# A change to a kernel

A Trainium2 kernel in raw Bass. Each change is traced through the code before it is run; then its result is given, and at the end why.

## The inputs

From the reference program:

~~~python
D_MODEL = 1024
BATCH = 1
SEQ = 1024
DEPTH = 1
HEAD_DIM = 64
N_HEADS = 8
N_KV_HEADS = 2
GQA_GROUP = N_HEADS // N_KV_HEADS
WINDOW = 128
BLOCK = 128
ROT_DIM = HEAD_DIM // 4
ROPE_THETA = 500000.0
ATTN_WIDTH = N_HEADS * HEAD_DIM
KV_WIDTH = N_KV_HEADS * HEAD_DIM
CHUNK = 128
G_GROUPS = 8
G_GROUP_DIM = 64
G_WIDTH = G_GROUPS * G_GROUP_DIM
Q_END = ATTN_WIDTH
K_END = Q_END + KV_WIDTH
V_END = K_END + KV_WIDTH
Z_END = V_END + 2 * G_WIDTH
GA_END = Z_END + D_MODEL
IN_COLS = GA_END + D_MODEL
N_GROUPS = 4
EXPERTS_PER_GROUP = 8
N_EXPERTS = N_GROUPS * EXPERTS_PER_GROUP
TOP_K = 2
D_EXPERT = 512
EPS = 1e-5
NEG_INF = -1e30
kernel_name = "hybrid_swa_sink_chunked_gmlp_hier_moe"
_drawn_inputs = setup_inputs
def setup_inputs(seed: int = 0) -> dict:
    key = jax.random.key(seed)
    ks = jax.random.split(key, 24)
    n = lambda k, shape, scale: jax.random.normal(k, shape, jnp.float32) * scale
    return {
        "x": n(ks[0], (BATCH, SEQ, D_MODEL), 1.0),
        "norm1_g": 1.0 + n(ks[1], (DEPTH, D_MODEL), 0.05),
        "w_in": n(ks[2], (DEPTH, D_MODEL, IN_COLS), D_MODEL ** -0.5),
        "attn_sinks": n(ks[3], (DEPTH, N_HEADS), 1.0),
        "gmlp_ln_g": 1.0 + n(ks[4], (DEPTH, G_WIDTH), 0.05),
        "gmlp_ln_b": n(ks[5], (DEPTH, G_WIDTH), 0.05),
        "gmlp_ws": n(ks[6], (DEPTH, G_GROUPS, CHUNK, CHUNK), CHUNK ** -0.5),
        "gmlp_bs": 1.0 + n(ks[7], (DEPTH, G_GROUPS, CHUNK), 0.1),
        "w_attn_branch": n(ks[8], (DEPTH, ATTN_WIDTH, D_MODEL), ATTN_WIDTH ** -0.5),
        "w_gmlp_branch": n(ks[9], (DEPTH, G_WIDTH, D_MODEL), G_WIDTH ** -0.5),
        "w_out": n(ks[10], (DEPTH, D_MODEL, D_MODEL), D_MODEL ** -0.5),
        "norm2_g": 1.0 + n(ks[11], (DEPTH, D_MODEL), 0.05),
        "router_group_w": n(ks[12], (DEPTH, D_MODEL, N_GROUPS), D_MODEL ** -0.5),
        "router_group_b": n(ks[13], (DEPTH, N_GROUPS), 0.01),
        "router_expert_w": n(ks[14], (DEPTH, D_MODEL, N_EXPERTS), D_MODEL ** -0.5),
        "router_expert_b": n(ks[15], (DEPTH, N_EXPERTS), 0.01),
        "expert_w_gate": n(ks[16], (DEPTH, N_EXPERTS, D_MODEL, D_EXPERT), D_MODEL ** -0.5),
        "expert_w_up": n(ks[17], (DEPTH, N_EXPERTS, D_MODEL, D_EXPERT), D_MODEL ** -0.5),
        "expert_w_down": n(ks[18], (DEPTH, N_EXPERTS, D_EXPERT, D_MODEL), D_EXPERT ** -0.5),
        "final_norm_g": 1.0 + n(ks[19], (D_MODEL,), 0.05),
    }
def setup_inputs(seed=0):
    import zlib
    import numpy as np
    out = dict(_drawn_inputs(seed))
    spreads = {}
    factors = {'attn_sinks': 6.922, 'router_group_b': 5.232, 'router_expert_b': 4.779}
    for name, (base, spread) in spreads.items():
        noise = np.random.default_rng([zlib.crc32(name.encode()), seed]).standard_normal(out[name].shape)
        drawn = base * np.exp(spread * noise) if base else spread * noise
        out[name] = __import__('jax').numpy.asarray(drawn.astype(out[name].dtype))
    for name, factor in factors.items():
        out[name] = (out[name] * factor).astype(out[name].dtype)
    return out
~~~

## The kernel

This version passes the check below. Parts that the changes do not touch are left out, as marked.

~~~python
from contextlib import ExitStack
import numpy as np
import concourse.bass as bass
from concourse import mybir
F32 = mybir.dt.float32
F32R = mybir.dt.float32r
BF16 = mybir.dt.bfloat16
I32 = mybir.dt.int32
ACT = mybir.ActivationFunctionType
ALU = mybir.AluOpType
AX_X = mybir.AxisListType.X
P = 128
SEQ = 1024
D = 1024
KT = D // P
TILES = SEQ // P
HEADS, KV_HEADS, HD = 8, 2, 64
PAIRS = HEADS // KV_HEADS
ROT = HD // 4
QKV = HEADS * HD + 2 * KV_HEADS * HD
GW = 512
GROUPS = 8
Z_U0 = QKV
Z_V0 = Z_U0 + GW
GA0 = Z_V0 + GW
GG0 = GA0 + D
IN_COLS = GG0 + D
# ... lines 28 to 31 left out
NEG = -1e30
HALF = 512
# ... lines 34 to 40 stand in the diff
LOGITS = GPAD + NE
FAR = 4096
SLAB_A, SLAB_B, SLAB_C0, SLAB_C1, SLAB_E0, SLAB_E1, SLAB_O, SLAB_X = 0, 3, 7, 10, 13, 16, 19, 23
# ... lines 44 to 46 left out
C_ID, C_SLOT, C_TRI, C_COS, C_SIN = 0, 128, 256, 384, 512
C_GROUP, C_IOTA32, C_P, C_TILE, C_J = 640, 672, 704, 705, 713
C_END = C_J + MAX_OVER + 1
M_CAUSAL = 5 * 256
M_END = M_CAUSAL + 128
def constants():
    c = np.zeros((P, C_END), np.float32)
    p = np.arange(P)
    c[:, C_ID:C_ID + P] = np.eye(P)
    c[:, C_SLOT:C_SLOT + P] = p[None] + 1
    c[:, C_TRI:C_TRI + P] = p[:, None] < p[None]
# ... lines 58 to 69 left out
    before = np.where(p[:, None] < p[None], 0, NEG)
# ... lines 71 to 76 left out
def wait(eng, sem, count):
    if type(count) is int and count <= 0:
        return
    eng.wait_ge(sem, count)
def wait_apart(eng, sem, count, carrier, more=()):
    for s, c in [(sem, count), *more]:
        wait(eng, s, c)
    if type(count) is not int:
        carrier()
# ... lines 86 to 99 left out
def build(nc, x, norm1_g, w_in, attn_sinks, gmlp_ln_g, gmlp_ln_b, gmlp_ws, gmlp_bs, w_attn_branch,
          w_gmlp_branch, w_out, norm2_g, router_group_w, router_group_b, router_expert_w,
          router_expert_b, expert_w_gate, expert_w_up, expert_w_down, final_norm_g, consts, masks,
          out, debug):
    def scratch(name, cols):
        if name in debug:
            return debug[name]
        return nc.dram_tensor(name, (SEQ, cols), F32, kind="Internal").ap()
    qkv_d = scratch("qkv_d", QKV)
# ... lines 109 to 111 left out
    am_d = scratch("am_d", D)
    mixed_d = scratch("mixed_d", D)
    h2_d = scratch("h2_d", D)
    acc_d = scratch("acc_d", D)
    x_rows = x[0]
    out_rows = out[0]
    win = w_in[0].rearrange("(k p) n -> p k n", p=P)
# ... lines 119 to 125 stand in the diff
    for c0, branch in ((GA0, wab), (GG0, wgb)):
        for c in range(2):
            lo, hi = c * HALF, (c + 1) * HALF
            slabs += [win[:, 0:4, c0 + lo:c0 + hi], win[:, 4:8, c0 + lo:c0 + hi], branch[:, :, lo:hi]]
    for h in range(2):
        for c in range(2):
            slabs.append(wo[:, 4 * h:4 * h + 4, c * HALF:(c + 1) * HALF])
    assert len(slabs) == SLAB_X
    with ExitStack() as ctx:
# ... lines 135 to 138 left out
        def sem(name):
            return ctx.enter_context(nc.semaphore(name))
# ... lines 141 to 143 left out
        sth = sb("sth", [P, KT, P], F32R)
        stl = sb("stl", [P, KT, P], F32R)
# ... lines 146 to 149 left out
        con = sb("con", [P, C_END])
        maskb = sb("maskb", [P, 5, 256], BF16)
        identb = sb("identb", [P, P], BF16)
        trib = sb("trib", [P, P], BF16)
# ... lines 154 to 166 left out
        mhalf = sb("mhalf", [P, 1])
        epsc = sb("epsc", [P, 1])
# ... lines 169 to 171 left out
        rstd = sb("rstd", [P, TILES])
        hrstd = sb("hrstd", [P, TILES])
# ... lines 174 to 179 left out
        pA = [ps("pA0", [P, 2, HALF]), ps("pA1", [P, 2, HALF])]
# ... lines 181 to 216 left out
        gf = area(late, 3072, D)
        e_hot = area(late, 4096, 512).bitcast(BF16).rearrange("p (i s) -> p i s", i=TILES)
        route = area(late, 5792, ITEMS * TILES * 5 // 2).bitcast(BF16).rearrange("p (m i c) -> p m i c", m=ITEMS, i=TILES)
        pos = area(late, 4608, ITEMS, TILES)
        junk = area(late, 5280, 512).bitcast(BF16)
# ... lines 222 to 234 left out
        wts = area(late, 7344, 4)
        mone = area(late, 7348, 1)
# ... lines 237 to 243 stand in the diff
        e_grow = sb("e_grow", [P, 1], I32)
        e_srow = sb("e_srow", [P, 1], I32)
# ... lines 246 to 249 left out
        over_n = sb("over_n", [P, 1], I32)
        o_sel = area(late, 7552, NE)
# ... lines 252 to 259 stand in the diff
            "x_turned", "xgt_done", "sq_done", "eps_done", "rstd_done"))
        tile_done, act_evac, dve_evac, rope_done = (sem(n) for n in ("tile_done", "act_evac", "dve_evac", "rope_done"))
        qkv_out = [sem("qkv_out0"), sem("qkv_out1")]
        qkv_in = [sem("qkv_in0"), sem("qkv_in1")]
        qk_turned, qT_done, kT_done, s_done, nmax_done, exp_done, p_turned, pT_done, pv_done, o_done = (sem(n) for n in (
            "qk_turned", "qT_done", "kT_done", "s_done", "nmax_done", "exp_done", "p_turned", "pT_done", "pv_done", "o_done"))
        sink_arg, sink_exp, zv_done, zv_read, hrstd_done = (sem(n) for n in (
            "sink_arg", "sink_exp", "zv_done", "zv_read", "hrstd_done"))
        z_out = [sem("z_out0"), sem("z_out1")]
        ao_out = [sem("ao_out0"), sem("ao_out1")]
        src_in = [sem("src_in0"), sem("src_in1")]
        z_in = [sem("z_in0"), sem("z_in1")]
        am_in = [sem("am_in0"), sem("am_in1")]
        g_out = [sem("g_out0"), sem("g_out1")]
        gate_out = [sem("gate_out0"), sem("gate_out1")]
        src_turned, hi_src, lo_src = (sem(n) for n in ("src_turned", "hi_src", "lo_src"))
        gelu_done, ln_stat, ln_eps, ln_rstd, ln_done, mix_done, g_done = (sem(n) for n in (
            "gelu_done", "ln_stat", "ln_eps", "ln_rstd", "ln_done", "mix_done", "g_done"))
        mix_in = [sem("mix_in0"), sem("mix_in1")]
        ox_in = [sem("ox_in0"), sem("ox_in1")]
        mix_turned, x2_done, sq2_done, eps2_done, rstd2_done, h2_done, h2_turned, h2T_done, log_done, log_read = (sem(n) for n in (
            "mix_turned", "x2_done", "sq2_done", "eps2_done", "rstd2_done", "h2_done", "h2_turned", "h2T_done", "log_done", "log_read"))
        acc_out, h2_out = sem("acc_out"), sem("h2_out")
        route_set, top_done, exps_done, ranks_done, pos_done, w_step, w_done, over_listed = (sem(n) for n in (
            "route_set", "top_done", "exps_done", "ranks_done", "pos_done", "w_step", "w_done", "over_listed"))
        pos_copied, hot_done, tab_done, tab_read, row_copied, xs_in, xs_turned, hi_xs, lo_xs = (sem(n) for n in (
            "pos_copied", "hot_done", "tab_done", "tab_read", "row_copied", "xs_in", "xs_turned", "hi_xs", "lo_xs"))
# ... lines 287 to 293 stand in the diff
        def expert_slab(e, j):
            if type(e) is int and e == 0:
# ... lines 296 to 324 left out
        def split_hi(act, base, times=0):
            slot, uses, _ = raw_slot(base, times)
            wait(act, raw_in[slot], uses * 16)
            wait(act, slab_free, base + times * 6 - SPLIT_SLOTS + 1)
            nc.scalar.activation(whi[:, base % SPLIT_SLOTS, :], raw_slots[slot], ACT.Copy).then_inc(hi_conv, 1)
        def split_lo(dve, base, times=0):
            slot, uses, _ = raw_slot(base, times)
            wait(dve, raw_in[slot], uses * 16)
# ... lines 333 to 336 left out
        def slab_ready(pe, base, times=0):
            wait(pe, hi_conv, base + times * 6 + 1)
            wait(pe, lo_conv, base + times * 6 + 1)
        def product(out_ap, hi, lo, base, col, width, k, k_slab, first, last):
            s = base % SPLIT_SLOTS
            at = k_slab * width[0] + col
            wh, wl = whi[:, s, at:at + width[1]], wlo[:, s, at:at + width[1]]
            nc.tensor.matmul(out_ap, hi[:, k, :], wh, start=first, stop=False)
            nc.tensor.matmul(out_ap, hi[:, k, :], wl, start=False, stop=False)
            return nc.tensor.matmul(out_ap, lo[:, k, :], wh, start=False, stop=last)
        block = ctx.enter_context(nc.Block())
        @block.sync
        def _(sp):
            def load(src, base, times=0):
# ... lines 351 to 353 left out
                dst = raw_slots[slot].rearrange("p (k n) -> p k n", n=src.shape[-1])
                sp.dma_start(dst, src).then_inc(raw_in[slot], 16)
# ... lines 356 to 358 left out
            def load_slabs(*numbers):
                for n in numbers:
                    if n < SLAB_X:
                        load(slabs[n], n)
                    else:
                        e, j = (0, n - SLAB_X) if n < SLAB_X + 4 else (1, n - SLAB_X - 4)
                        load(expert((expert_w_gate, expert_w_up)[j // 2], e, j % 2), n)
# ... lines 366 to 373 stand in the diff
                sp.dma_start(b_qkv[:, u, :], qkv_d[rows(t), :]).then_inc(qkv_in[u], 16)
            def stage_a(pair, u, first, last):
# ... lines 376 to 382 left out
            def prepare_b():
                load_slabs(6, 7)
# ... lines 385 to 388 left out
            load_slabs(8)
# ... lines 390 to 398 left out
            def load_sum(c_stage, t, u, pair):
                wait(sp, gate_out[u], 64 * (c_stage - 2) + 16 * pair + 16)
                col = (c_stage - 2) * HALF
                sp.dma_start(c_z[u][:, 0:HALF], am_d[rows(t), col:col + HALF]).then_inc(am_in[u], 16)
# ... lines 403 to 423 left out
            for c_stage in range(4):
# ... lines 425 to 427 left out
                def stage_c(pair, u, first, last):
# ... lines 429 to 444 left out
                    sp.dma_start(dst_d[rows(t), col:col + HALF], c_out[:, u, :]).then_inc(gate_out[u], 16)
# ... lines 446 to 459 left out
            def stage_o(pair, u, first, last):
# ... lines 461 to 465 left out
                sp.dma_start(acc_d[rows(t), :], o_x2).then_inc(acc_out, 16)
# ... lines 467 to 470 left out
            over_tiles(sp, stage_o, before_last=lambda: load_slabs(25, 26))
            sp.wait_ge(acc_out, 16 * TILES)
            load_slabs(27)
# ... lines 474 to 484 left out
            with sp.Fori(0, MAX_OVER) as item:
                with sp.If(n_over > item):
                    e = sp.value_load(over_ei[0:1, bass.ds(item, 1)], min_val=0, max_val=NE - 1)
# ... lines 488 to 507 stand in the diff
            pool.dma_start(bs[:], gmlp_bs).then_inc(small_in, 16)
            pool.dma_start(sinks[:], attn_sinks.broadcast_to([P, HEADS])).then_inc(small_in, 16)
            pool.dma_start(router_w[:, :, 0:N_GRP], router_group_w[0].rearrange("(k p) n -> p k n", p=P)).then_inc(small_in, 16)
            pool.dma_start(router_w[:, :, GPAD:], router_expert_w[0].rearrange("(k p) n -> p k n", p=P)).then_inc(small_in, 16)
            pool.dma_start(router_b[:, 0:N_GRP], router_group_b.broadcast_to([P, N_GRP])).then_inc(small_in, 16)
            pool.dma_start(router_b[:, GPAD:], router_expert_b.broadcast_to([P, NE])).then_inc(small_in, 16)
            def inverse_root(src, eps_sem, eps_count, dst, done):
                nc.gpsimd.tensor_tensor(src, src, epsc[:], ALU.add).then_inc(eps_sem, 1)
                wait(pool, eps_sem, eps_count)
                nc.gpsimd.tensor_tensor(dst, src, mhalf[:], ALU.pow).then_inc(done, 1)
            def stage_a(pair, u, first, last):
                t = 2 * pair + u
                wait_apart(pool, sq_done, t + 1, carry(0))
# ... lines 521 to 526 stand in the diff
                causal = m_in[:, M_CAUSAL:M_END].unsqueeze(1).broadcast_to([P, GROUPS, P])
                nc.gpsimd.tensor_tensor(wsT[:], wsT[:], causal, ALU.mult).then_inc(setup_done, 1)
            over_tiles(pool, stage_a, before_last=set_up)
            pool.wait_ge(ws_turned, 1)
            for n, v in enumerate((gmlp_ln_g, gmlp_ln_b)):
                pool.dma_start(chan[:, n, :], v.broadcast_to([P, GW])).then_inc(chan_in, 16)
            def ln_root(pair, u, first, last):
                t = 2 * pair + u
                wait_apart(pool, ln_stat, t + 1, carry(0))
                inverse_root(lnmv[:, u, 1:2], ln_eps, t + 1, lnrs[:, u:u + 1], ln_rstd)
            over_tiles(pool, ln_root)
            pool.wait_ge(ln_done, TILES)
            pool.dma_start(chan[:].rearrange("p a n -> p (a n)"), norm2_g.broadcast_to([P, D])).then_inc(g2_in, 16)
            pool.wait_ge(dve_evac, 4 * TILES)
            nc.gpsimd.memset(mone, -1.0).then_inc(w_done, 2)
            nc.gpsimd.tensor_copy(route[:, 0:NE, :, 0], con[:, C_P:C_P + 1].unsqueeze(2).broadcast_to([P, NE, TILES]))
            nc.gpsimd.tensor_copy(route[:, 0:NE, :, 1], con[:, C_TILE:C_TILE + TILES].unsqueeze(1).broadcast_to([P, NE, TILES]))
            def weights(t, u):
                G = nc.gpsimd
                wait_apart(pool, exps_done, t + 1, carry(7))
# ... lines 547 to 558 left out
                G.tensor_tensor(wq[:, 2, :], wq[:, 0, :], wq[:, 1, :], ALU.add)
# ... lines 560 to 573 left out
            def norm2_root(pair, u, first, last):
                t = 2 * pair + u
                wait_apart(pool, sq2_done, t + 1, carry(0))
                inverse_root(meansq[:, u:u + 1], eps2_done, t + 1, rstd2[:, u:u + 1], rstd2_done)
                if not (type(t) is int and t < 2):
                    weights(t - 2, u)
# ... lines 580 to 590 stand in the diff
            def gather(m):
                wait_apart(pool, tab_read, m + 1, carry(3))
                nc.gpsimd.tensor_copy(e_grow[:], e_row[:, bass.ds(m, 1)]).then_inc(row_copied, 1)
                wait_apart(pool, row_copied, m + 1, carry(4), [(xs_turned, m)])
                nc.gpsimd.indirect_dma_start(
                    out=e_xs, out_offset=None, in_=h2_d,
                    in_offset=bass.IndirectOffsetOnAxis(ap=e_grow[:, 0:1], axis=0),
                    bounds_check=SEQ - 1, oob_is_err=False).then_inc(xs_in, 16)
            def scatter(m):
                wait_apart(pool, y_out, 16 * m, carry(5))
                nc.gpsimd.tensor_copy(e_srow[:], e_row[:, bass.ds(m, 1)]).then_inc(srow_copied, 1)
                wait_apart(pool, srow_copied, m + 1, carry(6), [(y_done, m + 1)])
                nc.gpsimd.indirect_dma_start(
                    out=acc_d, out_offset=bass.IndirectOffsetOnAxis(ap=e_srow[:, 0:1], axis=0),
                    in_=e_y, in_offset=None, bounds_check=SEQ - 1, oob_is_err=False,
                    compute_op=ALU.add).then_inc(y_out, 16)
            pool.wait_ge(pos_done, 1)
# ... lines 608 to 615 stand in the diff
                    one_hot(e + 2)
                if not fixed or 2 <= e <= NE + 1:
# ... lines 618 to 628 left out
            with pool.Fori(0, MAX_OVER) as item:
                with pool.If(n_over > item):
                    one_hot(item + NE, [(over_pos, item + 1)])
                    gather(item + NE)
                    scatter(item + NE)
                    pool.drain()
                    wait_apart(pool, y_out, (item + NE + 1) * 16, carry(0))
# ... lines 636 to 652 stand in the diff
                wait(act, half_free, n - 1)
                nc.scalar.activation(sth[:, 4 * h:4 * h + 4, :], xgt[:, 4 * h:4 * h + 4, rows(t_next)], ACT.Copy).then_inc(hi_half, 1)
            def square_a(t, u, pair):
# ... lines 656 to 658 left out
                nc.scalar.activation(a_junk, a_x[:, u, :], ACT.Square, scale=D ** -0.5,
                                     accum_out=meansq[:, u:u + 1]).then_inc(sq_done, 1)
# ... lines 661 to 667 left out
            def stage_a(pair, u, first, last):
# ... lines 669 to 677 left out
                scale = rstd[:, bass.ds(t, 1)]
                nc.scalar.activation(a_qkv[:, u, 0:512].rearrange("p (j m d) -> p m j d", m=2, d=HD),
                                     pA[u][:, 0, :].rearrange("p (m j d) -> p m j d", m=2, d=HD), ACT.Copy, scale=scale)
                nc.scalar.activation(a_qkv[:, u, 512:QKV], pA[u][:, 1, 0:256], ACT.Copy, scale=scale).then_inc(act_evac, 1)
# ... lines 682 to 687 left out
            def stage_b(pair, u, first, last):
# ... lines 689 to 715 left out
                scale = rstd[:, bass.ds(t, 1)]
                nc.scalar.activation(b_z[:, 1, :], pA[0][:, 0, :], ACT.Copy, scale=scale).then_inc(zv_read, 1)
                stage_half(1, t_next, half_no(1, t + 1, 1), 1)
                act.drain()
                wait_apart(act, half_free, half_no(1, t, 1) + 1, carry)
                nc.scalar.activation(b_z[:, 0, :], pA[0][:, 1, :], ACT.Copy, scale=scale).then_inc(act_evac, 1)
            over_tiles(act, stage_b, [lambda: split_hi(act, 7)], lambda: split_hi(act, 8))
            for c_stage in range(4):
# ... lines 724 to 731 left out
                def stage_c(pair, u, first, last):
# ... lines 733 to 746 left out
                    nc.scalar.activation(c_out[:, u, :], pA[u][:, 0, :], ACT.Tanh, scale=hrstd[:, bass.ds(t, 1)]).then_inc(act_evac, 1)
                n0 = (SLAB_C0, SLAB_C1, SLAB_E0, SLAB_E1)[c_stage] + 3
                over_tiles(act, stage_c, [lambda n=n: split_hi(act, n) for n in (n0, n0 + 1)], lambda: split_hi(act, n0 + 2))
            def stage_mix(t, h):
                wait(act, mix_turned, 2 * t + h + 1)
                wait(act, half_free, half_no(6, t, h) - 1)
                nc.scalar.activation(sth[:, 4 * h:4 * h + 4, :].rearrange("p k t -> p (k t)"), pX[:, h, :], ACT.Copy, scale=0.5).then_inc(hi_half, 1)
# ... lines 754 to 761 left out
            def router_exps(t, u):
                act.drain()
                wait(act, top_done, t + 1)
                wait(act, w_done, t + 1)
                nc.scalar.activation(gexp, lg[:, u, 0:N_GRP], ACT.Exp, bias=ntop[:, u, 0:1], accum_out=gsum[:, u])
                nc.scalar.activation(ex[:, u], e8[:, u, 1:2], ACT.Exp, bias=ntop[:, u, 1:2]).then_inc(exps_done, 1)
            def stage_o(pair, u, first, last):
# ... lines 769 to 771 left out
                if not first:
# ... lines 773 to 778 left out
                nc.scalar.activation(junk, o_x2, ACT.Square, scale=D ** -0.5, accum_out=meansq[:, u:u + 1]).then_inc(sq2_done, 1)
                if not (type(t) is int and t < 2):
# ... lines 781 to 788 stand in the diff
            def stage_xs(m, item=None):
                wait(act, xs_turned, m + 1)
                wait(act, slab_free, before(up_count, m, item))
                nc.scalar.copy(sth[:, 0:4, :].rearrange("p k t -> p (k t)"), pX[:, 0, :])
                nc.scalar.copy(sth[:, 4:8, :].rearrange("p k t -> p (k t)"), pX[:, 1, :]).then_inc(hi_xs, 1)
            def silu(m, item=None):
                wait(act, slab_free, gate_count(m, item))
                wait(act, hid_done, m)
                nc.scalar.activation(e_sil, pA[0][:, 0, :], ACT.Silu).then_inc(sil_done, 1)
# ... lines 798 to 801 left out
            def scaled_y(m, item=None):
                wait(act, slab_free, down_count(m, item))
                wait(act, y_out, 16 * m)
                nc.scalar.activation(e_y, pA[1][:, :, :].rearrange("p a n -> p (a n)"), ACT.Copy,
                                     scale=e_ws[:, bass.ds(m, 1)]).then_inc(y_done, 1)
# ... lines 807 to 835 left out
            with act.Fori(0, MAX_OVER) as item:
                with act.If(n_over > item):
                    stage_xs(item + NE, item)
                    for j in range(6):
                        split_hi(act, *over_slab(item, j))
                    silu(item + NE, item)
# ... lines 842 to 850 stand in the diff
            V.memset(epsc[:], EPS)
            V.memset(mhalf[:], -0.5).then_inc(mh_set, 1)
            V.memset(onesb[:], 1.0)
# ... lines 854 to 862 stand in the diff
                                g1[:].unsqueeze(2).broadcast_to([P, KT, P]), ALU.mult).then_inc(xgt_done, 1)
            def stage_half(t_next, n, h):
                wait(dve, hi_half, n + 1)
                wait(dve, half_free, n - 1)
                V.tensor_sub(stl[:, 4 * h:4 * h + 4, :], xgt[:, 4 * h:4 * h + 4, rows(t_next)],
                             sth[:, 4 * h:4 * h + 4, :].bitcast(F32)).then_inc(lo_half, 1)
            dve.wait_ge(g1_in, 16)
# ... lines 870 to 876 left out
            def stage_a(pair, u, first, last):
# ... lines 878 to 885 left out
                prod = a_rot[:, 0, :].rearrange("p (h d) -> p h d", d=ROT)
# ... lines 887 to 892 stand in the diff
                V.tensor_tensor(turn[:, :, 8:16], heads[:, :, 0:8], table(C_SIN, 8, 8), ALU.mult)
                dve.drain()
                V.tensor_tensor(heads[:, :, 0:ROT], prod, turn, ALU.add).then_inc(rope_done, 1)
            over_tiles(dve, stage_a, [lambda: split_lo(dve, 3), lambda: split_lo(dve, 4)], lambda: split_lo(dve, 5))
            dve.wait_ge(small_in, 16 * 6)
            V.tensor_scalar(nsinks[:], sinks[:], -1.0, None, ALU.mult)
            dve.wait_ge(rstd_done, TILES)
            V.tensor_scalar(hrstd[:], rstd[:], 0.5, None, ALU.mult).then_inc(hrstd_done, 1)
            V.memset(b_kT, 0.0)
            dve.drain()
            def stage_b(pair, u, first, last):
# ... lines 904 to 906 left out
                V.tensor_copy(b_v[:, u, :], b_qkv[:, u, 640:QKV])
# ... lines 908 to 910 left out
                V.tensor_copy(lnst[:, 0:1], mhalf[:]).then_inc(kT_done, 1)
# ... lines 912 to 935 left out
                V.tensor_tensor(sinke[:], sinks[:], nmax[:], ALU.add).then_inc(sink_arg, 1)
# ... lines 937 to 951 left out
            for c_stage in range(4):
# ... lines 953 to 960 left out
                def ln_apply(t, u):
# ... lines 962 to 967 left out
                    V.tensor_tensor(v, v, chan[:, 1, :], ALU.add).then_inc(ln_done, 1)
                if gmlp:
                    dve.wait_ge(chan_in, 32)
# ... lines 971 to 1017 left out
            dve.wait_ge(g2_in, 16)
# ... lines 1019 to 1022 left out
            def keep_logits(t, u):
                wait(dve, log_done, t + 1)
                wait(dve, w_done, t + 1)
                V.tensor_tensor(lg[:, u, :], p6[:, 0:LOGITS], router_b[:], ALU.add).then_inc(log_read, 1)
# ... lines 1027 to 1045 left out
            def stage_o(pair, u, first, last):
# ... lines 1047 to 1053 left out
                V.tensor_tensor(o_x2, pA[u][:, :, :].rearrange("p a n -> p (a n)"), o_x[:, u, :], ALU.add).then_inc(x2_done, 1)
                if not first:
# ... lines 1056 to 1063 left out
                if not first:
# ... lines 1065 to 1070 left out
            V.tensor_copy(e_tab[:], mhalf[:].broadcast_to([P, 5])).then_inc(route_set, 1)
            dve.wait_ge(ranks_done, 1)
            V.tensor_copy(count, p6[:, TILES * NE:(TILES + 1) * NE])
# ... lines 1074 to 1082 stand in the diff
                for n in range(1, TILES):
                    then(V.scalar_tensor_tensor(out=over, in0=count, scalar=n * P + 0.5, in1=over, op0=ALU.is_gt, op1=ALU.add))
                then(V.tensor_copy(ends, over))
                for n in (1, 2, 4, 8, 16):
                    then(V.tensor_copy(other, ends))
                    then(V.tensor_tensor(ends[:, n:NE], other[:, n:NE], other[:, 0:NE - n], ALU.add))
                then(V.tensor_copy(over_n[:], ends[:, NE - 1:NE]))
                ends_bc = ends.unsqueeze(1).broadcast_to([P, MAX_OVER + 1, NE])
                numbers = con[:, C_J:C_J + MAX_OVER + 1]
                then(V.tensor_tensor(passed, ends_bc, numbers.unsqueeze(2).broadcast_to([P, MAX_OVER + 1, NE]), ALU.is_le))
                then(V.tensor_reduce(over_e[:], passed, AX_X, ALU.add))
# ... lines 1094 to 1097 left out
                V.tensor_scalar(over_shift[:], over_shift[:], 1.0, float(P), ALU.add, ALU.mult).then_inc(over_listed, 1)
            def tables(m):
                wait(dve, tab_done, m + 1)
                V.tensor_copy(e_tab[:], p7[:, 0:5])
                dve.drain()
                V.scalar_tensor_tensor(out=e_row[:, bass.ds(m, 1)], in0=e_tab[:, 0:1], scalar=float(FAR), in1=e_tab[:, 1:2],
                                       op0=ALU.add, op1=ALU.add)
                V.tensor_reduce(e_ws[:, bass.ds(m, 1)], e_tab[:, 2:5], AX_X, ALU.add)
                dve.drain()
                V.tensor_copy(e_tab[:, 0:1], mhalf[:]).then_inc(tab_read, 1)
            def stage_xs(m, item=None):
                wait(dve, hi_xs, m + 1)
                V.tensor_sub(stl[:, :, :].rearrange("p k t -> p (k t)"), pX[:, :, :].rearrange("p a n -> p (a n)"),
                             sth[:, :, :].rearrange("p k t -> p (k t)").bitcast(F32)).then_inc(lo_xs, 1)
            def hidden(m, item=None):
# ... lines 1113 to 1115 left out
                V.tensor_tensor(e_hid, e_sil, pA[0][:, 1, :], ALU.mult).then_inc(hid_done, 1)
            def stage_hid(m, item=None):
                wait(dve, hi_hid, m + 1)
# ... lines 1119 to 1129 stand in the diff
                if not fixed or 1 <= e < NE - 1:
                    split_lo(dve, *expert_slab(e + 1, 0))
# ... lines 1132 to 1144 left out
                if not fixed or e + 2 < NE:
                    tables(e + 2)
# ... lines 1147 to 1159 left out
            with dve.Fori(0, MAX_OVER) as item:
                with dve.If(n_over > item):
                    then(V.tensor_scalar(o_sel[:], con[:, C_IOTA32:C_IOTA32 + NE], over_e[:, bass.ds(item, 1)], None, ALU.is_equal))
                    V.tensor_tensor(picked, route[:, 0:NE, :, :].rearrange("p e i c -> p (i c) e"),
                                    o_sel[:].unsqueeze(1).broadcast_to([P, TILES * 5, NE]), ALU.mult)
                    then(V.tensor_tensor(ppicked, pos[:, 0:NE, :].rearrange("p e i -> p i e"),
                                         o_sel[:].unsqueeze(1).broadcast_to([P, TILES, NE]), ALU.mult))
                    V.tensor_reduce(small[:, 0:TILES * 5], picked, AX_X, ALU.add)
                    then(V.tensor_reduce(small[:, TILES * 5:TILES * 6], ppicked, AX_X, ALU.add))
                    V.tensor_copy(route[:, bass.ds(item + NE, 1), :, :].rearrange("p a i c -> p (a i c)"),
                                  small[:, 0:TILES * 5])
                    then(V.tensor_scalar(pos[:, bass.ds(item + NE, 1), :].rearrange("p a i -> p (a i)"),
                                         small[:, TILES * 5:TILES * 6],
                                         over_shift[:, bass.ds(item, 1)], None, ALU.subtract))
                    V.tensor_copy(e_tab[:, 0:1], mhalf[:]).then_inc(over_pos, 1)
                    tables(item + NE)
                    stage_xs(item + NE, item)
                    for j in range(6):
                        split_lo(dve, *over_slab(item, j))
                    hidden(item + NE, item)
# ... lines 1180 to 1187 stand in the diff
            T = nc.tensor
            def turn_x(t, u, pair):
                wait(pe, x_in[u], 16 * pair + 16)
                wait(pe, xgt_done, t)
                for k in range(KT):
                    last_ = T.transpose(pX[:, k // 4, (k % 4) * P:(k % 4) * P + P], a_x[:, u, k * P:(k + 1) * P], ident)
                last_.then_inc(x_turned, 1)
# ... lines 1195 to 1215 stand in the diff
                if last:
                    pe.drain().then_inc(slab_free, 2)
            def turn_ws():
                pe.wait_ge(ws_in, 16)
# ... lines 1220 to 1224 left out
            def stage_b(pair, u, first, last):
                t = 2 * pair + u
                if first:
# ... lines 1228 to 1403 left out
            def table(m):
                wait(pe, hot_done, m + 1)
                wait(pe, tab_read, m)
                for i in range(TILES):
                    rhs = route[:, bass.ds(m, 1), i, :].rearrange("p a c -> p (a c)")
                    last_ = T.matmul(p7[:, 0:5], e_hot[:, i, :], rhs, start=(i == 0), stop=(i == TILES - 1))
                last_.then_inc(tab_done, 1)
            def turn_xs(m):
                wait(pe, xs_in, m * 16 + 16)
# ... lines 1413 to 1416 left out
            def gate_or_up(m, c, slab_of):
                for h in range(2):
                    base, times = slab_of(2 * c + h)
                    slab_ready(pe, base, times)
                    for k in range(4 * h, 4 * h + 4):
                        last_ = product(pA[0][:, c, :], sth, stl, base, 0, (HALF, HALF), k, k % 4, k == 0, k == KT - 1)
# ... lines 1423 to 1429 left out
            def down(m, slab_of):
# ... lines 1431 to 1433 left out
                for h in range(2):
                    base, times = slab_of(4 + h)
                    slab_ready(pe, base, times)
                    for k in range(2 * h, 2 * h + 2):
                        for c in range(2):
# ... lines 1439 to 1446 stand in the diff
                    return expert_slab(e, j)
# ... lines 1448 to 1458 left out
                if not fixed or e + 2 < NE:
                    table(e + 2)
# ... lines 1461 to 1505 left out
~~~

## The check

Each version is built for the chip and then run in the instruction-level simulator with its race detector on. The run must end, and the outputs must be finite and agree with the reference within bounds. A version can fail by a data race, a semaphore race, a deadlock, NaN or inf, wrong values, a read of memory that it has not written, or a refusal by the build. The simulator fills memory that was never written with NaN and refuses most reads of bytes that still belong to an earlier tile. The race detector takes semaphore waits and drains, with what follows from them, as order. Queue order serves between TensorE's matmuls and transposes, except in the row-tile case below; on another engine it does not order a compute instruction's write after an earlier compute instruction's read, whatever the distance. It also counts as data races, when nothing orders them, two engines on one PSUM bank and 32-partition quadrant, reads included; two matmuls from different row tiles of one tiling mode into one bank and quadrant; and two Pool instructions in which different Q7 cores both read or both write the same 16 partitions, the cores being counted from each operand's start partition. A wait on an engine's compute instruction covers its earlier compute instructions. Most reads of SBUF or PSUM bytes last written under another tensor's name are refused, padding included.

## Change 1, to the kernel above

~~~diff
--- before.py
+++ after.py
@@ -34,7 +34,6 @@
 SLAB = 2048
 RAW_SLOTS, SPLIT_SLOTS = 3, 6
 MORE_SLOTS = 3
-PARTS = 4
 MAX_OVER = 2 * SEQ // P - 1
 ITEMS = NE + MAX_OVER
 GPAD = 8
@@ -119,7 +118,7 @@
     wab = w_attn_branch[0].rearrange("(k p) n -> p k n", p=P)
     wgb = w_gmlp_branch[0].rearrange("(k p) n -> p k n", p=P)
     wo = w_out[0].rearrange("(k p) n -> p k n", p=P)
-    slabs = [win[:, 0:4, 0:HALF], win[:, 4:8, 0:HALF], win[:, :, HALF:QKV]]
+    slabs = [win[:, 0:4, 0:HALF], win[:, :, HALF:QKV], win[:, 4:8, 0:HALF]]
     for h in range(2):
         for c0 in (Z_V0, Z_U0):
             slabs.append(win[:, 4 * h:4 * h + 4, c0:c0 + HALF])
@@ -237,7 +236,7 @@
         over, ends, other, count = (area(late, 7352 + NE * n, NE) for n in range(4))
         small = area(late, 7480, 64)
         raw_slots = [raw[:, n, :] for n in range(RAW_SLOTS)] + [area(arena, n * SLAB, SLAB) for n in range(MORE_SLOTS)]
-        f_x = [raw_slots[n].rearrange("p (i n) -> p i n", n=D) for n in range(PARTS)]
+        f_x = [raw_slots[t // 2][:, (t % 2) * D:(t % 2 + 1) * D] for t in range(TILES)]
         e_ws = sb("e_ws", [P, ITEMS])
         e_row = sb("e_row", [P, ITEMS], I32)
         e_tab = sb("e_tab", [P, 5])
@@ -252,8 +251,8 @@
         raw_in = [sem(f"raw_in{n}") for n in range(RAW_SLOTS + MORE_SLOTS)]
         hi_conv, lo_conv, slab_free = sem("hi_conv"), sem("lo_conv"), sem("slab_free")
         hi_half, lo_half, half_free = sem("hi_half"), sem("lo_half"), sem("half_free")
-        con_in, g1_in, mask_in, ws_in, small_in, chan_in, g2_in, gf_in = (sem(n) for n in (
-            "con_in", "g1_in", "mask_in", "ws_in", "small_in", "chan_in", "g2_in", "gf_in"))
+        ident_in, con_in, g1_in, mask_in, ws_in, small_in, chan_in, g2_in, gf_in = (sem(n) for n in (
+            "ident_in", "con_in", "g1_in", "mask_in", "ws_in", "small_in", "chan_in", "g2_in", "gf_in"))
         setup_done, ws_turned, ws_copied, mh_set = sem("setup_done"), sem("ws_turned"), sem("ws_copied"), sem("mh_set")
         x_in = [sem("x_in0"), sem("x_in1")]
         x_turned, xgt_done, sq_done, eps_done, rstd_done = (sem(n) for n in (
@@ -287,7 +286,7 @@
         sil_done, hid_done, hid_turned, hi_hid, lo_hid, y_done, srow_copied, y_out = (sem(n) for n in (
             "sil_done", "hid_done", "hid_turned", "hi_hid", "lo_hid", "y_done", "srow_copied", "y_out"))
         over_pos = sem("over_pos")
-        f_in, f_out, moe_done = [sem(f"f_in{n}") for n in range(PARTS)], sem("f_out"), sem("moe_done")
+        f_in, f_out, moe_done = [sem(f"f_in{n}") for n in range(TILES)], sem("f_out"), sem("moe_done")
         f_sq, f_eps, f_rstd, f_norm = sem("f_sq"), sem("f_eps"), sem("f_rstd"), sem("f_norm")
         def half_no(stage, t, h):
             return 16 * stage + 2 * t + h
@@ -366,8 +365,10 @@
             def ahead(t):
                 return not (type(t) is int and t > TILES - 3)
             sp.dma_start(a_x[:, 0, :], x_rows[0:P, :]).then_inc(x_in[0], 16)
-            load_slabs(0, 1, 2)
+            load_slabs(0, 1)
             sp.dma_start(a_x[:, 1, :], x_rows[P:2 * P, :]).then_inc(x_in[1], 16)
+            load_slabs(2)
+            sp.dma_start(con[:, P:], consts[:, P:]).then_inc(con_in, 16)
             load_slabs(3, 4, 5)
             def load_qkv(t, u, count):
                 wait(sp, qkv_out[u], count)
@@ -488,20 +489,18 @@
                     for j in range(6):
                         w = (expert_w_gate, expert_w_up, expert_w_down)[j // 2]
                         load(expert(w, e, j % 2), *over_slab(item, j))
-            two = TILES // PARTS
-            def part_rows(d, n):
-                return d[n * two * P:(n + 1) * two * P, :].rearrange("(i p) n -> p i n", p=P)
             sp.wait_ge(moe_done, 1)
-            for n in range(PARTS):
-                sp.dma_start(f_x[n], part_rows(acc_d, n)).then_inc(f_in[n], 16)
-            for n in range(PARTS):
-                sp.wait_ge(f_norm, (n + 1) * two)
-                sp.dma_start(part_rows(out_rows, n), f_x[n]).then_inc(f_out, 16)
-            sp.wait_ge(f_out, 16 * PARTS)
+            for t in range(TILES):
+                sp.dma_start(f_x[t], acc_d[t * P:(t + 1) * P, :]).then_inc(f_in[t], 16)
+            for t in range(TILES):
+                sp.wait_ge(f_norm, t + 1)
+                sp.dma_start(out_rows[t * P:(t + 1) * P, :], f_x[t]).then_inc(f_out, 16)
+            sp.wait_ge(f_out, 16 * TILES)
         @block.gpsimd
         def _(pool):
             def carry(place):
                 return lambda: nc.gpsimd.tensor_tensor(scrap[:, place:place + 1], mhalf[:], mhalf[:], ALU.add)
+            pool.wait_ge(raw_in[1], 16)
             pool.dma_start(m_in, masks).then_inc(mask_in, 16)
             pool.dma_start(chan[:].rearrange("p a n -> p (a n)").rearrange("p (g q) -> p g q", q=P),
                            gmlp_ws[0].rearrange("g q p -> q g p")).then_inc(ws_in, 16)
@@ -521,6 +520,9 @@
                 inverse_root(meansq[:, u:u + 1], eps_done, t + 1, rstd[:, bass.ds(t, 1)], rstd_done)
             pool.wait_ge(mh_set, 1)
             def set_up():
+                pool.wait_ge(con_in, 16)
+                nc.gpsimd.tensor_copy(identb[:], con[:, C_ID:C_ID + P])
+                nc.gpsimd.tensor_copy(trib[:], con[:, C_TRI:C_TRI + P])
                 pool.wait_ge(mask_in, 16)
                 nc.gpsimd.tensor_copy(maskb[:, :, :].rearrange("p a n -> p (a n)"), m_in[:, 0:M_CAUSAL])
                 pool.wait_ge(ws_copied, 1)
@@ -580,11 +582,10 @@
             over_tiles(pool, norm2_root)
             weights(TILES - 2, 0)
             weights(TILES - 1, 1)
-            pool.dma_start(gf, final_norm_g.rearrange("(a n) -> a n", a=1).broadcast_to([P, D])).then_inc(gf_in, 16)
             def one_hot(m, more=()):
                 wait_apart(pool, tab_done, m, carry(1), more)
                 nc.gpsimd.tensor_copy(e_pos[:], pos[:, bass.ds(m, 1), :].rearrange("p a i -> p (a i)")).then_inc(pos_copied, 1)
-                wait_apart(pool, pos_copied, m, carry(2))
+                wait_apart(pool, pos_copied, m - 1, carry(2))
                 for i in range(TILES):
                     last = nc.gpsimd.tensor_scalar(e_hot[:, i, :], con[:, C_SLOT:C_SLOT + P], e_pos[:, i:i + 1], None, ALU.is_equal)
                 last.then_inc(hot_done, 1)
@@ -608,8 +609,8 @@
             pool.wait_ge(h2_out, 16 * TILES)
             pool.wait_ge(acc_out, 16 * TILES)
             gather(0)
-            one_hot(1)
             gather(1)
+            pool.dma_start(gf, final_norm_g.rearrange("(a n) -> a n", a=1).broadcast_to([P, D])).then_inc(gf_in, 16)
             def step(e):
                 fixed = type(e) is int
                 if not fixed or e + 2 < NE:
@@ -636,17 +637,14 @@
             pool.drain()
             pool.wait_ge(y_out, 16 * NE)
             nc.gpsimd.tensor_tensor(scrap[:, 0:1], mhalf[:], mhalf[:], ALU.add).then_inc(moe_done, 1)
-            for n in range(PARTS):
-                pool.wait_ge(f_sq, 2 * n + 2)
-                cols = slice(2 * n, 2 * n + 2)
-                nc.gpsimd.tensor_tensor(rstd[:, cols], rstd[:, cols], epsc[:].broadcast_to([P, 2]), ALU.add).then_inc(f_eps, 1)
-                pool.wait_ge(f_eps, n + 1)
-                nc.gpsimd.tensor_tensor(hrstd[:, cols], rstd[:, cols], mhalf[:].broadcast_to([P, 2]), ALU.pow).then_inc(f_rstd, 1)
+            for t in range(TILES):
+                pool.wait_ge(f_sq, t + 1)
+                inverse_root(rstd[:, t:t + 1], f_eps, t + 1, hrstd[:, t:t + 1], f_rstd)
         @block.scalar
         def _(act):
             def carry():
                 nc.scalar.activation(scrap_a[:], epsc[:], ACT.Copy)
-            act.dma_start(con[:], consts).then_inc(con_in, 16)
+            act.dma_start(con[:, 0:P], consts[:, 0:P]).then_inc(ident_in, 16)
             act.dma_start(g1[:], norm1_g).then_inc(g1_in, 16)
             act.wait_ge(mh_set, 1)
             def stage_half(stage, t_next, n, h):
@@ -781,8 +779,8 @@
                     router_exps(t - 2, u)
             over_tiles(act, stage_o, [lambda: split_hi(act, 23), lambda: split_hi(act, 24)])
             h2T(TILES - 1)
+            router_exps(TILES - 2, 0)
             split_hi(act, 25)
-            router_exps(TILES - 2, 0)
             router_exps(TILES - 1, 1)
             for n in range(26, 29):
                 split_hi(act, n)
@@ -842,9 +840,9 @@
                     stage_hid(item + NE, item)
                     scaled_y(item + NE, item)
             for t in range(TILES):
-                act.wait_ge(f_in[t // 2], 16)
+                act.wait_ge(f_in[t], 16)
                 wait(act, f_sq, t)
-                nc.scalar.activation(junk, f_x[t // 2][:, t % 2, :], ACT.Square, scale=D ** -0.5, accum_out=rstd[:, t:t + 1]).then_inc(f_sq, 1)
+                nc.scalar.activation(junk, f_x[t], ACT.Square, scale=D ** -0.5, accum_out=rstd[:, t:t + 1]).then_inc(f_sq, 1)
         @block.vector
         def _(dve):
             V = nc.vector
@@ -854,9 +852,6 @@
             V.memset(b_v[:, 1, :], 0.0)
             V.memset(router_w[:, :, N_GRP:GPAD], 0.0)
             V.memset(router_b[:, N_GRP:GPAD], NEG)
-            dve.wait_ge(con_in, 16)
-            V.tensor_copy(identb[:], con[:, C_ID:C_ID + P])
-            V.tensor_copy(trib[:], con[:, C_TRI:C_TRI + P])
             def x_to_sbuf(t):
                 wait(dve, x_turned, t + 1)
                 V.tensor_tensor(xgt[:, :, rows(t)], pX[:, :, :].rearrange("p a (k t) -> p (a k) t", t=P),
@@ -887,6 +882,8 @@
                 turn = a_rot[:, 1, :].rearrange("p (h d) -> p h d", d=ROT)
                 def table(c0, lo, n):
                     return con[:, bass.ds(t * ROT + c0 + lo, n)].unsqueeze(1).broadcast_to([P, 10, n])
+                if first:
+                    dve.wait_ge(con_in, 16)
                 wait(dve, rope_done, t)
                 V.tensor_tensor(prod, heads[:, :, 0:ROT], table(C_COS, 0, ROT), ALU.mult)
                 V.tensor_tensor(turn[:, :, 0:8], heads[:, :, 8:16], table(C_SIN, 0, 8), ALU.mult)
@@ -1074,9 +1071,12 @@
             then(V.scalar_tensor_tensor(out=pos[:, 0:NE, :].rearrange("p e i -> p i e"),
                                         in0=p6[:, 0:TILES * NE].rearrange("p (i e) -> p i e", e=NE), scalar=1.0, in1=chosen,
                                         op0=ALU.add, op1=ALU.mult))
-            for i in range(TILES):
-                last_ = V.tensor_scalar(e_hot[:, i, :], con[:, C_SLOT:C_SLOT + P], pos[:, 0, i:i + 1], None, ALU.is_equal)
-            last_.then_inc(hot_done, 1)
+            def first_hots(m):
+                wait(dve, tab_done, m)
+                for i in range(TILES):
+                    last_ = V.tensor_scalar(e_hot[:, i, :], con[:, C_SLOT:C_SLOT + P], pos[:, m, i:i + 1], None, ALU.is_equal)
+                last_.then_inc(hot_done, 1)
+            first_hots(0)
             V.memset(small, 0.0).then_inc(pos_done, 1)
             def list_overflow():
                 then(V.memset(over, 0.0))
@@ -1119,11 +1119,12 @@
                 V.tensor_sub(btl[:, :, :].rearrange("p k t -> p (k t)"), p6[:],
                              bth[:, :, :].rearrange("p k t -> p (k t)").bitcast(F32)).then_inc(lo_hid, 1)
             tables(0)
+            first_hots(1)
+            tables(1)
             split_lo(dve, 26)
             split_lo(dve, 27)
             stage_xs(0)
             split_lo(dve, 28)
-            tables(1)
             list_overflow()
             def step(e):
                 fixed = type(e) is int
@@ -1180,8 +1181,8 @@
                     stage_hid(item + NE, item)
             dve.wait_ge(gf_in, 16)
             for t in range(TILES):
-                dve.wait_ge(f_rstd, t // 2 + 1)
-                V.scalar_tensor_tensor(out=f_x[t // 2][:, t % 2, :], in0=f_x[t // 2][:, t % 2, :], scalar=hrstd[:, t:t + 1], in1=gf,
+                dve.wait_ge(f_rstd, t + 1)
+                V.scalar_tensor_tensor(out=f_x[t], in0=f_x[t], scalar=hrstd[:, t:t + 1], in1=gf,
                                        op0=ALU.mult, op1=ALU.mult).then_inc(f_norm, 1)
         @block.tensor
         def _(pe):
@@ -1195,21 +1196,21 @@
             def half_ready(n):
                 wait(pe, hi_half, n + 1)
                 wait(pe, lo_half, n + 1)
-            pe.wait_ge(con_in, 16)
+            pe.wait_ge(ident_in, 16)
             turn_x(0, 0, 0)
             def stage_a(pair, u, first, last):
                 t = 2 * pair + u
                 wait(pe, act_evac, t - 1)
                 for h in range(2):
                     half_ready(half_no(0, t, h))
-                    slab_ready(pe, SLAB_A + h)
+                    slab_ready(pe, SLAB_A + 2 * h)
                     for k in range(4 * h, 4 * h + 4):
-                        last_ = product(pA[u][:, 0, :], sth, stl, SLAB_A + h, 0, (HALF, HALF), k, k % 4, k == 0, k == KT - 1)
+                        last_ = product(pA[u][:, 0, :], sth, stl, SLAB_A + 2 * h, 0, (HALF, HALF), k, k % 4, k == 0, k == KT - 1)
                     if last and h == 0:
                         last_.then_inc(slab_free, 1)
-                    slab_ready(pe, SLAB_A + 2)
+                    slab_ready(pe, SLAB_A + 1)
                     for k in range(4 * h, 4 * h + 4):
-                        last_ = product(pA[u][:, 1, 0:256], sth, stl, SLAB_A + 2, 0, (256, 256), k, k, k == 0, k == KT - 1)
+                        last_ = product(pA[u][:, 1, 0:256], sth, stl, SLAB_A + 1, 0, (256, 256), k, k, k == 0, k == KT - 1)
                     last_.then_inc(half_free, 1)
                     if h == 0 and not last:
                         turn_x(t + 1, 1 - u, pair + u)
@@ -1439,8 +1440,8 @@
                             last_ = product(pA[1][:, c, :], bth, btl, base, c * HALF, (D, HALF), k, k % 2, k == 0, k == 3)
                     last_.then_inc(slab_free, 1)
             table(0)
+            table(1)
             turn_xs(0)
-            table(1)
             def step(e):
                 fixed = type(e) is int
                 def slab_of(j):
~~~

### Trace

1. The hunks in order.
- `PARTS` goes.
- `slabs[1]` and `slabs[2]` swap.
- `f_x` becomes eight [P, D] views.
- `ident_in` is new, and `f_in` grows from 4 to 8 semaphores.
- SP: x tile 1 now goes before slab 2, and SP loads `con[:, P:]`.
- SP tail: eight loads and eight stores.
- Pool: a wait on `raw_in[1]`; `identb` and `trib` written in `set_up`; the `gf` load moved; `pos_copied` waited at `m - 1`; `one_hot(1)` gone; the final root done per tile.
- ACT: loads only `con[:, 0:P]`; `router_exps(6, 0)` goes before `split_hi(25)`; the final squares use `f_in[t]`.
- DVE: the `con_in` wait and two copies leave; a wait enters `stage_a`; `first_hots(0)` and `first_hots(1)`; `tables(1)` is earlier; the final scaling is per tile.
- PE: `ident_in`; slab indices in `stage_a`; `table(1)` before `turn_xs(0)`.

2. Slab swap. Slab 1 is now `win[:, :, 512:768]`, 8 x 256 = 2048 columns, and slab 2 is `win[:, 4:8, 0:512]`, 4 x 512 = 2048. `load` rearranges by `src.shape[-1]`, so both fit a raw slot. PE at h=0 uses slab `SLAB_A + 0` with k 0..3 and width 512. At h=1 it uses `SLAB_A + 2` with `k % 4` for k 4..7. The narrow product uses `SLAB_A + 1` with width 256 and index k. These match the contents. The waits are `hi_conv` 1, 2, 3, 2, in an order the split queue can meet.

3. Freeing. Does slab 1 get released too early? On the last tile, `slab_free` rises by 1 after h=0, when only slab 0 is finished, then by 2 after the drain, covering slabs 1 and 2. Slab 7 overwrites split slot 1 after `slab_free` 2, which needs that drain.

4. Split of `con`. PE transposes with `ident`, columns 0..127, and waits `ident_in`. DVE's printed readers use C_SIN, C_COS, C_SLOT and beyond, all from SP's DMA; rope waits `con_in` when `first`. The columns from 128 to the end are written once, and `con_in` gets exactly 16.

5. Pool's `tensor_copy(identb[:], con[:, C_ID:C_ID + P])` reads columns 0..127, but the line above waits only `con_in`, the other DMA. Is `ident_in` implied? `set_up` is passed as `before_last`, so Pool has by then waited `sq_done` for earlier tiles. The square of tile 2 reads `a_x[:, 0, :]` reloaded by SP. That reload must follow PE's transpose of tile 0 (`x_turned`), which follows `pe.wait_ge(ident_in, 16)`. The chain `ident_in`, `x_turned`, `x_in`, `sq_done`, Pool orders the read, and the checker accepts what follows from waits. The reload's wait itself is in left-out lines, but without it the earlier code would race on `a_x`.

6. Who reads `identb` and `trib`? Their DVE producer went away. They are now written on Pool before `setup_done`, incremented by the `wsT` product; a wait on an engine's compute instruction covers its earlier compute instructions, so a waiter on `setup_done` also sees both copies. `maskb` is written in the same place and already needs that wait on its reader. PE's `if first:` lines in `stage_b` are left out, so which semaphore PE waits cannot be read. The bf16 mask beside a bf16 identity points to both feeding the same matmul. This stays the main residual doubt.

7. `pool.wait_ge(raw_in[1], 16)`. Can it hang? SP issues slabs 0 and 1 with only x tile 0 before them and nothing from Pool required. Could two loads share the count? A reload of raw slot 1 needs its conversion, which itself waited for 16, so the first load alone always meets this wait. Pool's small loads only start later; DVE waits `small_in` after its stage A.

8. Item counts. `first_hots(0)` gives `hot_done` 1. PE `table(0)` gives `tab_done` 1; DVE `tables(0)` gives `tab_read` 1. `first_hots(1)` waits `tab_done` 1, so the old `e_hot` is read out, then `hot_done` is 2. `table(1)` waits `hot_done` 2 and `tab_read` 1, then `tab_done` is 2. `tables(1)` waits that, and its write of `e_tab` follows the previous `tab_read` copy through PE. Pool's first `one_hot` is m=2: it waits `tab_done` 2, copies (`pos_copied` 1), waits m - 1 = 1, and raises `hot_done` to 3. At m=31 the count is 30; in the overflow, m=32 gives 31. All agree.

9. Is there a cycle from `tables(1)` moving before `split_lo(26)`? By its own waits `table(1)` needs only DVE's `hot_done` 2 and `tab_read` 1, not Pool or slab 26. `turn_xs(0)` follows and needs `gather(0)`, which needs `tab_read` 1. `gather(1)` needs `xs_turned` 1, which comes from PE. No loop closes. The `gf` load sits after it and has its own area; DVE waits `gf_in` only at the end.

10. `router_exps(6, 0)` before `split_hi(25)`. It waits `top_done` 7 and `w_done` 7. `w_done` starts at 2 and needs Pool's weights for tile 4, whose exponentials were issued in `stage_o`. `top_done` 7 must not sit behind `split_lo(25)` on DVE, since the low part needs the high part. DVE's place for both is in left-out lines. The `if not first:` blocks suggest that tile 6 is ranked during `stage_o(7)`, ahead of the tail. No cycle is visible. `act.drain()` still guards `gexp` reuse.

11. Final tail. `f_x[7]` is `raw_slots[3][:, 1024:2048]`, within 2048, the same bytes as before. `f_in[t]` gets 16 once each; `f_sq`, `f_eps`, `f_rstd` and `f_norm` each reach 8, with waits t + 1. `inverse_root` takes [P, 1] operands in SBUF and waits between its two steps. ACT writes `rstd` column t+1 while Pool works on column t, so they are disjoint. `f_out` ends at 128 = 16 x 8. Five more semaphores leave the total, on the names printed, under the 256 on the core, of which some are reserved.

12. Weighing. No printed line yields a fault. The riskiest new access is Pool's read of the identity columns under `con_in`; it is closed by PE's `ident_in` wait reaching Pool through `x_turned` and `sq_done`. Left-out lines decide PE's wait for `identb` and DVE's place for `split_lo(25)`; if the first were missing, a data race could come, if the second were adverse, a deadlock. The forecast is a pass.

Verdict before the run: it passes the check (chance of passing: 77 in 100).

### Result

The version failed with a data race.

~~~text
RaceCondition: Single-core race (core 0)
WRITE(e_grow) without proper synchronization with prior op READ(e_grow) that updates xs_in to 16, but this WRITE only waited on xs_in >= 0.
Prior Instruction I-1331 :  PL DMACopy out=[dt.float32@xgt_set:[[8192, 128], [1, 1024]]] in=[dt.float32@h2_d_set:[[1024, 1024], [1, 1024]], dt.int32@e_grow_set:[[1, 128], [1, 1]], R[Pool_val_1023_1329]] queue=qPoolDynamic mode=Copy oob_is_err=False cce_op=AluOpType.bypass single_packet=False ant_dge_precooked=False  update:S[xs_in]+=16
Current Instruction I-1333 :  PL TensorCopy wait:S[tab_read]>=2 out=[dt.int32@e_grow_set:[[1, 128], [1, 1]]] in=[dt.int32@e_row_set+1:[[47, 128], [1, 1]]]  update:S[row_copied]++1
~~~

## Trying a fix

The message says that Pool's I-1333, the copy of `e_row` column 1 into `e_grow`, has waited for `tab_read` 2 and `xs_in` 0, while I-1331, the first gather, may still be reading its row numbers from `e_grow` until `xs_in` reaches 16. In the kernel before the change, DVE ran `tables(1)` after `stage_xs(0)`. `tab_read` 2 therefore followed `hi_xs` 1, `xs_turned` 1 and `xs_in` 16. The change puts `tables(1)` ahead of `stage_xs(0)`, and `table(1)` ahead of `turn_xs(0)`, so that path is gone. `gather` waits for `xs_turned` at m only after its copy, which protects `e_xs` but not `e_grow`. The copy itself needs that wait. Placing it in `gather` keeps the early tables and covers every m. `scatter` already waits for `y_out` at 16 * m before writing `e_srow`.

~~~diff
--- before.py
+++ after.py
@@ -591,5 +591,5 @@
                 last.then_inc(hot_done, 1)
             def gather(m):
-                wait_apart(pool, tab_read, m + 1, carry(3))
+                wait_apart(pool, tab_read, m + 1, carry(3), [(xs_turned, m)])
                 nc.gpsimd.tensor_copy(e_grow[:], e_row[:, bass.ds(m, 1)]).then_inc(row_copied, 1)
                 wait_apart(pool, row_copied, m + 1, carry(4), [(xs_turned, m)])
~~~

PE raises `xs_turned` to m only after `xs_in` has reached 16 * m, so the copy now follows the previous gather's read. The first gather adds no wait, because m is 0. Each later gather already needed the same count before its DMA, and nothing printed depends on `row_copied` outside Pool, so no cycle should close. No count or space changes. What remains is an ordering in left-out step lines that also leaned on the old place of `tables(1)`. Chance of passing: 84 in 100.

The patched version passed the check.

The run confirms that the missing order was the fault; the patched version was not run on a chip. The patch cures it, and the early tables stay. The wait for `xs_turned` is slightly more than needed, since the gather's completion would do: the small copy can no longer overlap the transposes of `turn_xs`. The same wait after the copy is now redundant and could go. The increment of `xs_turned` stands in left-out lines of `turn_xs`; that it follows the printed wait for `xs_in` is not printed, but the passing run agrees with it.

## Why change 1 failed

The deciding rule: on Pool, queue order does not order a compute instruction's write after an earlier DMA's read, whatever the distance; here the gather may still be reading `e_grow` until `xs_in` reaches 16. Before the change the order was implied twice: `tables(1)` stood behind `stage_xs(0)` on DVE, and `table(1)` stood behind `turn_xs(0)` on PE.

On the chip the harm is unclear. The Trainium skill's GPSIMD Engine Reference says that consecutive Pool instructions do not hold the Q7 cores back and that two cores generate the descriptors, so other cores could overwrite indices early. That is an inference, and no chip run tests it.

The trace in hindsight. Step 9 went wrong. It took up `table(1)` before `turn_xs(0)` and found that it "needs only DVE's `hot_done` 2 and `tab_read` 1", but asked only whether a cycle closes. It did not ask what `tab_read` 2 had implied in the old order. It also wrote that "`gather(1)` needs `xs_turned` 1", as if this covered the whole call, while the printed copy into `e_grow` stands before that wait.

Step 8 traced the same counters and closed with "All agree" without listing `e_grow` and its reader, the gather DMA.

Step 12 therefore said falsely that "No printed line yields a fault" and ranked the wrong access as riskiest. The patched version keeps the `con_in` read of the identity columns that step 5 examined, so that was no fault for the checker.

To carry over. When a producer such as `table(1)` is moved ahead of a consumer such as `turn_xs(0)`, list what each later wait on its counters used to imply, and check that every reused buffer that a compute instruction rewrites after a DMA's read, such as the index buffer of an indirect DMA, has before its rewrite, not after it, a wait that follows the completion of the earlier read or an explicit drain that covers that read.
